# A change to a kernel

A Trainium2 kernel in Tile. Each change is traced through the code before it is run; then its result is given, and at the end why.

## The inputs

From the reference program:

~~~python
D_MODEL = 1024
BATCH = 1
SEQ = 256
DEPTH = 1
CHUNK = 64
D_MIX = 2 * D_MODEL
SSD_WIDTH = D_MIX // 2
SSD_HEAD_DIM = 64
SSD_HEADS = SSD_WIDTH // SSD_HEAD_DIM
SSD_GROUPS = 2
SSD_HPG = SSD_HEADS // SSD_GROUPS
SSD_STATE = 128
SSD_CONV = 4
SSD_CONV_CH = SSD_WIDTH + 2 * SSD_GROUPS * SSD_STATE
SC_WIDTH = D_MIX - SSD_WIDTH
SC_GROUP_DIM = 64
SC_GROUPS = SC_WIDTH // SC_GROUP_DIM
SC_CONV = 3
IN_COLS = SSD_WIDTH + SSD_CONV_CH + SSD_HEADS + 3 * SC_WIDTH
N_EXPERT_GROUPS = 4
EXPERTS_PER_GROUP = 8
N_EXPERTS = N_EXPERT_GROUPS * EXPERTS_PER_GROUP
TOP_K_IN_GROUP = 2
D_FF_EXPERT = D_MODEL // 2
EXPERT_BLOCK = 128
EPS = 1e-6
D_MIX_2 = D_MODEL
D_LRU = D_MIX_2 // 2
LRU_BLOCKS = 8
LRU_BLOCK = D_LRU // LRU_BLOCKS
CONV_WIDTH = 4
LRU_C = 8.0
GLA_HEADS = 4
GLA_DV = (D_MIX_2 - D_LRU) // GLA_HEADS
GLA_DK = GLA_DV // 2
GLA_K = GLA_HEADS * GLA_DK
GLA_V = GLA_HEADS * GLA_DV
GATE_RANK = 16
GATE_TAU = 16.0
D_FF = ((8 * D_MODEL // 3 + 255) // 256) * 256
def setup_inputs(seed=0):
    out = dict(first_inputs(seed))
    for name, value in second_inputs(seed + 1).items():
        if name != "x":
            out[name + "_2"] = value
    return out
def setup_inputs(seed=0):
    import zlib
    import numpy as np
    out = dict(_drawn_inputs(seed))
    spreads = {}
    factors = {'norm1_2': 2.931,
     'lru_ba_2': 42.729,
     'lru_bi_2': 33.63,
     'gla_b_alpha_2': 8.0,
     'gla_norm_2': 6.733,
     'norm2_2': 4.272,
     'final_norm_2': 7.755,
     'conv_b_2': 4.27}
    for name, (base, spread) in spreads.items():
        noise = np.random.default_rng([zlib.crc32(name.encode()), seed]).standard_normal(out[name].shape)
        drawn = base * np.exp(spread * noise) if base else spread * noise
        out[name] = __import__('jax').numpy.asarray(drawn.astype(out[name].dtype))
    for name, factor in factors.items():
        out[name] = (out[name] * factor).astype(out[name].dtype)
    return out
~~~

## The kernel

This version passes the check below. Parts that the changes do not touch are left out, as marked.

~~~python
from collections import deque
from contextlib import ExitStack
import concourse.bass as bass
import concourse.tile as tile
from concourse import mybir
from concourse._compat import with_exitstack
F32 = mybir.dt.float32
F32R = mybir.dt.float32r
I32 = mybir.dt.int32
BF16 = mybir.dt.bfloat16
AF = mybir.ActivationFunctionType
ALU = mybir.AluOpType
AX = mybir.AxisListType
PSUM = bass.MemoryType.PSUM
D = 1024
T = 256
NE = 32
CAP = 32
EPS = 1e-6
# ... lines 20 to 35 left out
def kernel_body(ctx: ExitStack, tc: tile.TileContext, *aps, dbg=None, stage=9):
    nc = tc.nc
    A = dict(zip(_INS, aps))
    out = aps[len(_INS)]
    V, S, P, G = nc.vector, nc.scalar, nc.tensor, nc.gpsimd
# ... lines 41 to 43 left out
    const = ctx.enter_context(tc.tile_pool(name="const", bufs=1, reuse_waits="tile"))
    ring = ctx.enter_context(tc.tile_pool(name="ring", bufs=RING))
    split = ctx.enter_context(tc.tile_pool(name="split", bufs=1, reuse_waits="tile"))
    big = ctx.enter_context(tc.tile_pool(name="big", bufs=1, reuse_waits="tile"))
    ctx.enter_context(tc.manual_schedule())
    small = ctx.enter_context(tc.tile_pool(name="small", bufs=2))
    pa = ctx.enter_context(ExitStack())
    work = pa.enter_context(tc.tile_pool(name="pa", bufs=1, reuse_waits="tile"))
    x_in = A["x"].rearrange("o (a p) d -> p (o a) d", p=128)
    h = big.tile([128, 2, D], F32, name="h")
# ... lines 54 to 56 left out
    G.iota(iot, pattern=[[1, 128]], base=0, channel_multiplier=-1)
    ident = const.tile([128, 128], F32, name="ident")
    V.tensor_scalar(ident, iot, 0.0, None, op0=ALU.is_equal)
    identb = const.tile([128, 128], BF16, name="identb")
    V.tensor_scalar(identb, iot, 0.0, None, op0=ALU.is_equal)
    after = const.tile([128, 128], BF16, name="after")
    V.tensor_scalar(after, iot, 0.0, -1.0e30, op0=ALU.is_lt, op1=ALU.mult)
    strict = const.tile([128, 128], F32, name="strict")
    V.tensor_scalar(strict, iot, 0.0, None, op0=ALU.is_gt)
# ... lines 66 to 68 left out
    def gain_rows(nm, eng=None):
        t = big.tile([128, D], F32, name="gain", tag="gain", bufs=2)
        ap = A[nm]
        (eng or nc.sync).dma_start(t, bass.AP(tensor=ap.tensor, offset=ap.offset, ap=[[0, 128], [1, D]]))
# ... lines 73 to 90 left out
    c_gn = r2.add(vec("gla_norm_2"), 1)
# ... lines 92 to 97 left out
    def more_raw(pool, n):
        raws.update(i=0, pool=pool, n=n)
# ... lines 100 to 103 left out
            return ring.tile(shape, F32, name="raw", tag="raw")
# ... lines 105 to 111 left out
    def raw_rows(ap, k0, n=4):
        t = raw_tile([128, 4, D])
# ... lines 114 to 133 left out
    G.iota(wfirst, pattern=[[-1, NE]], base=NE, channel_multiplier=0, allow_small_or_imprecise_dtypes=True)
    slots = const.tile([128, 128], F32, name="slots")
    G.iota(slots, pattern=[[1, 128]], base=-FAR, channel_multiplier=0, allow_small_or_imprecise_dtypes=True)
    fold = const.tile([64, 32], F32, name="fold")
    cols1 = const.tile([128, 128], F32, name="cols1")
    cols2 = const.tile([128, 128], F32, name="cols2")
# ... lines 140 to 153 left out
    def rsqrt_of(v, y, tmp, steps=3):
        V.tensor_scalar(tmp.bitcast(I32), v.bitcast(I32), 1, None, op0=ALU.logical_shift_right)
        V.tensor_scalar(y.bitcast(I32), tmp.bitcast(I32), -1.0, MAGIC, op0=ALU.mult, op1=ALU.add)
        for _ in range(steps):
            V.scalar_tensor_tensor(tmp, y, -0.5, y, op0=ALU.mult, op1=ALU.mult)
            V.tensor_tensor(tmp, tmp, v, op=ALU.mult)
            V.scalar_tensor_tensor(y, tmp, 1.5, y, op0=ALU.add, op1=ALU.mult)
    def token_rstd(src, scratch):
# ... lines 162 to 166 left out
        V.tensor_scalar(v, ss, 1.0 / D, EPS, op0=ALU.mult, op1=ALU.add)
        y = small.tile([128, 2], F32, name="y")
        tmp = small.tile([128, 2], F32, name="tmp")
        rsqrt_of(v, y, tmp)
# ... lines 171 to 177 left out
        V.tensor_scalar(t.bitcast(I32), v.bitcast(I32), 1, None, op0=ALU.logical_shift_right)
# ... lines 179 to 185 left out
    def to_channels(src, tiles, hi, lo):
        for a, n, _ in HALF:
# ... lines 188 to 192 left out
            S.activation(hi[:, ks, ts], pt, AF.Copy)
            V.tensor_tensor(lo[:, ks, ts], pt, hi[:, ks, ts].bitcast(F32), op=ALU.subtract)
# ... lines 195 to 197 left out
    def across_mm(dg, dst, p):
        P.matmul(p, ones, dg.rearrange("p a b -> p (a b)"), start=True, stop=True)
        S.activation(dst, p, AF.Copy)
    lo_on = [V]
    def hilo(src, shape, bufs=4):
        hi = split.tile([128, 1024], F32R, name="hi", tag="hi", bufs=bufs)
        lo = split.tile([128, 1024], F32R, name="lo", tag="lo", bufs=bufs)
        n = shape[0] * shape[1]
        hv = hi[:, :n].rearrange("p (a b) -> p a b", a=shape[0])
        lv = lo[:, :n].rearrange("p (a b) -> p a b", a=shape[0])
        S.activation(hv, src, AF.Copy)
        lo_on[0].tensor_tensor(lv, src, hv.bitcast(F32), op=ALU.subtract)
# ... lines 210 to 216 left out
    def at(i, f, *args):
        due.setdefault(i, []).append((f, args))
    def later(n, f, *args):
        at(cur[0] + n, f, *args)
    pre = {}
    def at_pre(i, f, *args):
        pre.setdefault(i, []).append((f, args))
    def later_pre(n, f, *args):
        at_pre(cur[0] + n, f, *args)
    def run_units(units, ahead=2, ready=(), pool=lambda i: False):
        n = len(units)
        ready = list(ready)
        while len(ready) < min(ahead, n):
            ready.append(units[len(ready)][0]())
        prev = None
        for i in range(n):
            cur[0] = i
            lo_on[0] = G if pool(i + ahead) else V
            if len(ready) <= i + ahead < n:
                ready.append(units[i + ahead][0]())
            for f, args in pre.pop(i, []):
                f(*args)
            res = units[i][1](ready[i])
            ready[i] = None
            if prev:
                prev()
            for f, args in due.pop(i, []):
                f(*args)
            prev = (lambda f=units[i][2], r=res: f(r)) if units[i][2] else None
        lo_on[0] = V
        cur[0] = n
        if prev:
            prev()
        while due or pre:
            cur[0] = min([*due, *pre])
            for f, args in pre.pop(cur[0], []) + due.pop(cur[0], []):
                f(*args)
# ... lines 254 to 258 left out
        S.activation(u, u, AF.Exp, scale=-1.0)
        for f in log1p_steps(u, dst):
            f()
    def conv_taps(dst, o, w, n):
        S.activation(dst, o, AF.Copy, scale=w(n - 1))
# ... lines 264 to 266 left out
    wg, wu, wd = A["w_gate"][0], A["w_up"][0], A["w_down"][0]
    EW = {}
    eloads = deque((e, m) for e in range(NE) for m in "gud")
    def load_expert():
        if eloads:
            e, m = eloads.popleft()
            if m == "d":
                EW[e, m] = raw_rows(wd[e], 0)
            else:
                t = raw_tile([128, 8, 512])
                nc.sync.dma_start(t, (wg if m == "g" else wu)[e].rearrange("(k p) c -> p k c", p=128))
                EW[e, m] = t
            if not eloads:
                more_raw(None, 0)
        elif skip:
            skip.pop()
        else:
            load_next2()
# ... lines 285 to 291 stand in the diff
            loads2.append((("fo", c // 2), 0))
    loads2.append((("fo", 5), 0))
    def load_next2():
        if loads2:
            nm, c0 = loads2.popleft()
            if nm[0] == "wo":
                R2[nm] = raw_rows(wo2, 4 * nm[1])
            elif nm[0] == "fo":
                R2[nm] = raw_rows(wfo, 4 * nm[1], min(4, NF - 4 * nm[1]))
            elif nm[0] == "fi":
                t = R2[nm] = raw_tile([128, 8, 2, 256])
                for i in range(2):
                    c0 = i * 128 * NF + nm[1] * 256
                    nc.sync.dma_start(t[:, :, i, :], wfi[:, c0:c0 + 256].rearrange("(k p) c -> p k c", p=128))
            else:
                R2[nm] = raw_cols("w_in_2", c0)
    def piece_split(e, j):
        return hilo(EW[e, "g" if j < 4 else "u"][:, 2 * (j % 4):2 * (j % 4) + 2, :], (2, 512))
    wo = A["w_out"][0]
# ... lines 311 to 317 left out
    pend = deque([("bc", 2048), ("xs0", 1024), ("xs1", 1536),
                  ("c0", 3600), ("v0", 4624), ("b0", 2576), ("c1", 4112), ("v1", 5136), ("b1", 3088),
                  ("z0", 0), ("z1", 512), (2, None), (3, None), (0, None), (1, None)])
    def load_next():
        if pend:
            nm, c0 = pend.popleft()
            R[nm] = raw_cols("w_in", c0, 4 if nm == "bc" else 1) if c0 is not None else raw_rows(wo, 4 * nm)
# ... lines 325 to 328 left out
    with ExitStack() as pp:
        psp = pp.enter_context(tc.tile_pool(name="psA0", bufs=1, space=PSUM, reuse_waits="tile"))
        xn = work.tile([128, 2, D], F32, name="xn", tag="xdt")
        norm_rows(xn, h, gmix)
        to_channels([xn[:, a, :] for a in range(2)], lambda a, n: psp.tile([128, 4, 128], F32, name="tp", tag="tp", bufs=4), hnh, hnl)
    ps = psum_a.enter_context(tc.tile_pool(name="psA", bufs=1, space=PSUM, reuse_waits="tile"))
    sums = ps.tile([64, T], F32, name="sums")
    def col_unit(src, c0, after, m=128):
        def sp():
            return hilo(src()[:, :, c0:c0 + m], (8, m))
        def mm(w):
            o = ps.tile([128, T], F32, name="mm", tag="mm", bufs=3)
            for k in range(8):
                mm3(o[:m], w[0][:, k, :], w[1][:, k, :], hnh[:, k, :], hnl[:, k, :], k == 0, k == 7)
            return o
        return sp, mm, after
# ... lines 345 to 355 left out
    def turned(dst_shape, rows):
        n = rows.shape[0]
        pt = ps.tile(dst_shape, F32, name="tp", tag="tp")
# ... lines 359 to 361 left out
    def turned_back(tok, n):
        pt = ps.tile([16, T], F32, name="tp", tag="tp")
# ... lines 364 to 368 left out
    def dt_a():
        S.activation(nega, alog, AF.Exp)
        V.tensor_copy(ts32[0], turned([128, 2, 16], dtx))
        later(1, dt_b)
    def dt_b():
        softplus_parts(ts32[0], ts32[1], ts32[2])
        later(1, dt_c)
    def dt_c():
# ... lines 377 to 379 left out
        later(1, dt_d)
    def dt_d():
# ... lines 382 to 385 left out
        later(1, dt_e)
    def dt_e():
        S.activation(ach[0:16, :], ac, AF.Copy)
        V.tensor_tensor(ach[32:48, :], ac, ach[0:16, :].bitcast(F32), op=ALU.subtract)
# ... lines 390 to 393 left out
    def turn_rows(rows, cols, r0, n):
        tr = ps.tile([128, 128], F32, name="tp", tag="tp")
        P.transpose(tr[:, :n], rows[r0:r0 + n, :], ident[r0:r0 + n, r0:r0 + n])
        V.tensor_copy(cols[:, r0:r0 + n], tr[:, :n])
    def after_xbc(dst, t):
        def f(o):
            acc = work.tile([128, T], F32, name="cacc", bufs=2)
            conv_taps(acc, o, lambda j: cols1[:, c_cw + 12 * j + t:c_cw + 12 * j + t + 1], 4)
            later(1, lambda: S.activation(dst, acc, AF.Silu, bias=cols1[:, c_cb + t:c_cb + t + 1]))
            if t == 11 or t in (3, 7):
                load_next()
        return f
    cb = work.tile([128, 2, 384], F32, name="cb")
    def do_cb(g):
        p = ps.tile([128, 384], F32, name="tp", tag="tp")
        P.matmul(p[:, 0:256], bc[:, g, 0:128], bc[:, 2 + g, :], start=True, stop=True)
        P.matmul(p[:, 256:384], bc[:, g, 128:256], bc[:, 2 + g, 128:256], start=True, stop=True)
        S.activation(cb[:, g, :], p, AF.Copy)
    xdt = {}
    def do_xdt(j):
        if j == 0:
            xdt["t"] = work.tile([128, 2, D], F32, name="xdt", tag="xdt")
        p = ps.tile([128, 2, 128], F32, name="tp", tag="tp")
# ... lines 417 to 423 left out
    def do_decay(j):
        e = work.tile([128, 2, 384], F32, name="ed", bufs=3)
        for i in range(2):
            hd = 2 * j + i
            p = ps.tile([128, 384], F32, name="acb", tag="acb", bufs=2)
            sl = sel[:, hd:hd + 1].to_broadcast([64, 128])
# ... lines 430 to 433 left out
            for b, r in enumerate((2, 4, 3)):
                s = slice(b * 128, (b + 1) * 128)
                S.activation(e[:, i, s], p[:, s], AF.Exp, bias=tmaj[:, r, hd:hd + 1])
# ... lines 437 to 447 left out
    def do_ysq(j):
# ... lines 449 to 455 left out
        later(1, sm)
    def after_z(j):
        def f(o):
            z = work.tile([128, T], F32, name="cacc", bufs=2)
            S.activation(z, o, AF.Silu)
            V.tensor_tensor(xs[:, j, :], xs[:, j, :], z, op=ALU.mult)
            later(1, do_ysq, j)
            if j % 4 == 3:
                load_next()
        return f
    sst = {}
    def rows_rstd(src, n, c, key):
        v = work.tile([16, T], F32, name="rr" + key)
        sst[key] = v
        S.activation(v[:n], src, AF.Copy, scale=1.0 / c)
        def mid():
            V.tensor_scalar(ts32[0][:, :, :n], turned([128, 2, 16], v[:n])[:, :, :n], EPS, None, op0=ALU.add)
            rsqrt_of(ts32[0][:, :, :n], ts32[1][:, :, :n], ts32[2][:, :, :n])
        def end():
            S.activation(v[:n], turned_back(ts32[1], n)[:n], AF.Copy)
        later(1, mid)
        later(2, end)
    def do_ssd_scale(g):
        p = ps.tile([128, T], F32, name="tp", tag="tp")
# ... lines 480 to 483 left out
    def make_selb():
        sst["selb"] = selb = work.tile([16, D], F32, name="selb", tag="bc")
        G.tensor_copy(selb.rearrange("p (h c) -> p h c", h=16),
# ... lines 487 to 496 left out
    def after_c(j):
        def f(o):
            if j % 4 == 0:
                scc["t"] = work.tile([128, 4, T], F32, name="scc", tag="scc")
            S.activation(scc["t"][:, j % 4, :], o, AF.Copy)
            if j % 4 == 3:
                load_next()
        return f
    def after_v(j):
        def f(o):
            u = scc["t"][:, j % 4, :]
            V.tensor_tensor(u, u, o, op=ALU.mult)
            later(1, conv_taps, sc[:, j, :], u,
                  lambda i: cols1[:, c_scw + 8 * i + j:c_scw + 8 * i + j + 1], 3)
            if j % 4 == 3:
                load_next()
        return f
    def after_b(j):
        def f(o):
            V.tensor_tensor(sc[:, j, :], sc[:, j, :], o, op=ALU.mult)
            later(1, do_scsq, j)
            if j % 4 == 3:
                load_next()
        return f
    def do_scsq(j):
# ... lines 522 to 527 left out
        later(1, sm)
# ... lines 529 to 531 left out
    units = [col_unit(src("bc"), t * 128, after_xbc(bc[:, t, :], 8 + t)) for t in range(4)]
    units.append(col_unit(lambda: wdt, 0, after_dt, m=16))
    units += [col_unit(src(f"xs{t // 4}"), (t % 4) * 128, after_xbc(xs[:, t, :], t)) for t in range(8)]
# ... lines 535 to 561 left out
    def split_rows(m, g):
        if g == 0:
            yhi[m] = work.tile([128, 8, T], F32R, name="yhi", tag=("hnh", "xdt")[m])
            if m == 0:
                lo = work.tile([128, 8, T], F32R, name="ylo", tag="hnl")
# ... lines 567 to 573 left out
    def row_unit(k, i):
        def sp():
            return hilo(R[k // 4][:, k % 4:k % 4 + 1, :], (1, D))
        def mm(w):
# ... lines 578 to 618 left out
        G.tensor_tensor(gains[2], gains[2], gains[1], op=ALU.mult)
# ... lines 620 to 627 left out
    mx = mx_stack.enter_context(tc.tile_pool(name="mx", bufs=1, reuse_waits="tile"))
# ... lines 629 to 636 left out
    L = ps.tile([128, 2, 36], F32, name="L", tag="acb", bufs=2)
# ... lines 638 to 643 left out
            pt = ps.tile([128, 4, 128], F32, name="tp", tag=("mm", "tp", "mm", "yp")[2 * a + n], bufs=(3, 1, 3, 1)[2 * a + n])
# ... lines 645 to 694 left out
    og, o1, o2 = t1(4, "og"), t1(NE, "o1"), t1(NE, "o2")
    el, At = t1(NE, "el"), t1(NE, "At")
    gl = L[:, :, 0:4]
# ... lines 698 to 731 left out
        V.tensor_scalar(g1, d, 1.0, None, op0=ALU.add)
        V.tensor_tensor(g1, g1, gw, op=ALU.mult)
        V.reciprocal(g1, g1)
        V.tensor_tensor(g2, g1, d, op=ALU.mult)
# ... lines 736 to 740 left out
    with ExitStack() as pp:
# ... lines 742 to 767 left out
        V.tensor_tensor(ex, gl, bcl(mg, 4), op=ALU.subtract)
        V.tensor_tensor(d, m2, m1, op=ALU.subtract)
        HS = {}
        def gather(g, hf):
# ... lines 772 to 785 left out
            S.activation(xv[:, :, :, 0:32], src, AF.Copy)
            V.tensor_tensor(xv[:, :, :, 32:64], src, xv[:, :, :, 0:32].bitcast(F32), op=ALU.subtract)
        P1, PY = {}, {}
        def piece(e, j):
            x0 = 64 * (e % 4)
            def mm(w):
# ... lines 792 to 800 left out
            return (lambda: piece_split(e, j)), mm, None
        def evac(e, i):
            t = mx.tile([64, 512], F32, name=f"p1s{i}")
            S.activation(t, P1[e, i], AF.Copy)
            P1[e, i] = t
        def turn(e):
# ... lines 807 to 811 left out
            sg = mx.tile([128, 4, 32], F32, name="sg", bufs=1)
            S.activation(sg, p[:, :, 0:32], AF.Silu)
            HS[e] = mx.tile([128, 4, 32], F32, name="hs", bufs=1)
            V.tensor_tensor(HS[e], sg, p[:, :, 32:64], op=ALU.mult)
# ... lines 816 to 825 left out
        def y_out(g):
            yh = split.tile([128, D], F32R, name="hi", tag="hi", bufs=4)
            yl = split.tile([128, D], F32R, name="lo", tag="lo", bufs=4)
            gs = CT[g][1]
            for n in range(2):
                ns = slice(n * 512, (n + 1) * 512)
                S.activation(yh[:, ns], PY[g][n], AF.Copy, scale=gs)
                V.scalar_tensor_tensor(yl[:, ns], PY[g][n], gs, yh[:, ns].bitcast(F32), op0=ALU.mult, op1=ALU.subtract)
            ysb[g] = yh, yl
        def combine(g, a, after=None):
# ... lines 836 to 843 left out
        def overflow():
            mr_stack.close()
            over = nc.values_load(cmax[0:1, 0:1], min_val=0, max_val=T)
            with tc.If(over > CAP), ExitStack() as ov:
                op_ = ov.enter_context(tc.tile_pool(name="ov", bufs=1))
                ow = ov.enter_context(tc.tile_pool(name="ow", bufs=2))
                def block(e, base):
# ... lines 851 to 870 left out
                    for nm, w in (("og", wg), ("ou", wu)):
# ... lines 872 to 880 left out
                    sg = op_.tile([128, 512], F32, name="osg")
                    S.activation(sg, pgu[0], AF.Silu)
                    V.tensor_tensor(sg, sg, pgu[1], op=ALU.mult)
                    p = ps.tile([128, 4, 128], F32, name="gp", tag="gp")
                    for f in range(4):
                        P.transpose(p[:, f, :], sg[:, f * 128:(f + 1) * 128], ident)
                    ht = op_.tile([128, 4, 128], F32, name="oht")
                    V.tensor_copy(ht, p)
                    y = op_.tile([128, D], F32, name="oy")
# ... lines 890 to 914 left out
        X2, early2 = {}, []
        def pools2():
            hn = ctx.enter_context(tc.tile_pool(name="hn", bufs=1, side="right", reuse_waits="tile"))
            X2["pool"] = ExitStack()
            xc = X2["pool"].enter_context(tc.tile_pool(name="xc", bufs=1, side="right", reuse_waits="tile"))
            X2["hi"], X2["lo"] = [hn.tile([128, 8, T], F32R, name=f"hn{i}") for i in "hl"]
            X2["g"], X2["x"] = [xc.tile([128, 2, D], F32, name=n) for n in ("g2", "xn2")]
            X2["sh"], X2["sg"] = [small.tile([128, 2, 2], F32, name=f"s{i}") for i in "hg"]
        def start2(a, n, ns):
            (V if a else G).tensor_tensor(X2["x"][:, a, ns], h[:, a, ns], gains[2][:, ns], op=ALU.mult)
            if not a:
                S.activation(X2["g"][:, a, ns], h[:, a, ns], AF.Square, accum_out=X2["sh"][:, a, n:n + 1])
        def split2(n):
            for _ in range(n):
                early2.append(hilo(*([(wz2, (8, 16))] + [(R2["kq"][:, :, 256 + j * 128:384 + j * 128], (8, 128))
                                                         for j in range(2)])[len(early2)]))
# ... lines 931 to 933 left out
        ps = pp.enter_context(tc.tile_pool(name="psE", bufs=1, space=PSUM, reuse_waits="tile"))
# ... lines 935 to 944 left out
        for e in range(NE):
            b = 8 * (e + 1)
            at(b - 4, evac, e, 0)
            at(b, evac, e, 1)
# ... lines 949 to 960 left out
        run_units([piece(e, j) for e in range(NE) for j in range(8)], ready=early)
        split2(1)
        to_channels([X2["x"][:, a, :] for a in range(2)], lambda a, n: ps.tile([128, 4, 128], F32, name="tp", tag=("p1", "p1", "p2", "gp")[2 * a + n],
                                                  bufs=(2, 2, 1, 1)[2 * a + n]), X2["hi"], X2["lo"])
        g2 = X2["g"]
        for a, n, ns in HALF:
            if a:
                S.activation(g2[:, a, ns], h[:, a, ns], AF.Square, accum_out=X2["sh"][:, a, n:n + 1])
        for a, n, ns in HALF:
            G.tensor_tensor(g2[:, a, ns], h[:, a, ns], gains[1][:, ns], op=ALU.mult)
            S.activation(X2["x"][:, a, ns], g2[:, a, ns], AF.Square, accum_out=X2["sg"][:, a, n:n + 1])
# ... lines 972 to 974 left out
    if stage == 2:
        X2["pool"].close()
        return
    with ExitStack() as pc:
        hnh, hnl = X2["hi"], X2["lo"]
        gains += [gain_rows("norm2_2", nc.gpsimd), gain_rows("final_norm_2", nc.gpsimd)]
        mix = ExitStack()
        mw = mix.enter_context(tc.tile_pool(name="mw", bufs=1, reuse_waits="tile"))
        rsb = mw.tile([128, T], F32, name="rsb")
        v1, v2, y1, y2, t2 = [small.tile([128, 2], F32, name=f"w{i}") for i in range(5)]
        dg = mw.tile([128, 2, 128], F32, name="dg", tag="sq2", bufs=2)
        def scales2():
            V.tensor_tensor(v1, X2["sh"][:, :, 0], X2["sh"][:, :, 1], op=ALU.add)
            V.tensor_tensor(v2, X2["sg"][:, :, 0], X2["sg"][:, :, 1], op=ALU.add)
            V.tensor_scalar(v1, v1, 1.0 / D, EPS, op0=ALU.mult, op1=ALU.add)
            V.tensor_scalar(t2, v1, EPS, None, op0=ALU.mult)
            V.scalar_tensor_tensor(v2, v2, 1.0 / D, t2, op0=ALU.mult, op1=ALU.add)
            rstd_chain(v2, y2, t2)
            across(y2, dg)
        def rows2_():
            rstd_chain(v1, y1, t2)
            for a in range(2):
                V.tensor_scalar(h[:, a, :], X2["g"][:, a, :], y1[:, a:a + 1], None, op0=ALU.mult)
            dump("x2", h)
        psm = ExitStack()
        ps = psm.enter_context(tc.tile_pool(name="psC", bufs=1, space=PSUM, reuse_waits="tile"))
        def buf(name, tag=None, dt=F32):
            return mw.tile([128, 4, T], dt, name=name, tag=tag or name)
        wab = [mw.tile([128, 4, 128], F32, name=f"wab{i}", tag=f"wab{i}") for i in range(2)]
        for t, src_ in zip(wab, (wa2, wi2)):
            G.memset(t, 0.0)
            for s in range(2):
                r = slice(s * 64, (s + 1) * 64)
                G.tensor_copy(t[r, :, r], src_[r])
        diag = mw.tile([128, 128], F32, name="diag")
        G.memset(diag, 0.0)
        for s in range(2):
            G.memset(diag[s * 64:(s + 1) * 64, s * 64:(s + 1) * 64], 1.0)
        cmask = mw.tile([128, T], F32, name="cmask")
        G.memset(cmask, 1.0)
        G.memset(cmask.rearrange("p (c t) -> p c t", c=4)[:, :, 0:1], 0.0)
# ... lines 1016 to 1025 stand in the diff
            def f(o):
                def w(j):
                    return cols2[:, c_cw2 + 4 * j + t:c_cw2 + 4 * j + t + 1]
                a = xf[:, t, :]
                x = rg[:, t, :]
                V.tensor_tensor(x, o, rsb, op=ALU.mult)
                def first():
                    S.activation(a, x, AF.Identity, scale=w(3), bias=cols2[:, c_cb2 + t:c_cb2 + t + 1])
                def rest():
                    for j in (2, 1, 0):
                        s = 3 - j
# ... lines 1037 to 1051 stand in the diff
            G.tensor_tensor(ix[:, t, :], ix[:, t, :], xf[:, t, :], op=ALU.mult)
        def lru_exp():
# ... lines 1054 to 1080 stand in the diff
        eb = mw.tile([128, 2, 4], F32, name="eb")
        c4 = "p j (c t) -> p j c t"
# ... lines 1083 to 1103 stand in the diff
                V.tensor_tensor_scan(zu[:, j, :], cmask, zb[:, j, :], 0.0, op0=ALU.mult, op1=ALU.add)
            bv = zu.rearrange(c4, c=4)
            be = bv[:, :, :, 63:64]
            V.tensor_tensor(za.rearrange(c4, c=4), be.to_broadcast([128, 2, 4, 64]), bv, op=ALU.subtract)
            later(1, lambda: [S.activation(za, za, AF.Exp, scale=1.0 / 16),
                              S.activation(eb.unsqueeze(3), be, AF.Exp, scale=1.0 / 16)])
            later(2, kq_decay)
        def kq_decay():
            V.tensor_tensor(kd, kd, za, op=ALU.mult)
            V.tensor_tensor(qd.rearrange(c4, c=4), qs.rearrange(c4, c=4),
                            eb.unsqueeze(3).to_broadcast([128, 2, 4, 64]), op=ALU.mult)
        def after_k(j):
            return lambda o: V.tensor_tensor(kd[:, j, :], o, rsb, op=ALU.mult)
        def after_q(j):
            def f(o):
                V.scalar_tensor_tensor(qs[:, j, :], o, 0.125, rsb, op0=ALU.mult, op1=ALU.mult)
                if j == 1:
                    load_next2()
            return f
        def k_turn():
            p = ps.tile([128, 2, 256], F32, name="tp", tag="tp")
            for a in range(2):
# ... lines 1126 to 1132 stand in the diff
            def mm(w):
                if i == 0:
                    Z["v"] = [ps.tile([128, 512], F32, name="op", tag="op", bufs=2) for _ in range(2)]
                for a in range(2):
                    ts = slice(a * 128, (a + 1) * 128)
                    for kk in range(2):
                        k = 2 * i + kk
                        P.matmul(Z["v"][a], hnh[:, k, ts], w[0][:, kk, :], start=(k == 0), stop=False)
                        P.matmul(Z["v"][a], hnh[:, k, ts], w[1][:, kk, :], start=False, stop=False)
                        P.matmul(Z["v"][a], hnl[:, k, ts], w[0][:, kk, :], start=False, stop=(k == 7))
            def af(_):
                for a in range(2):
                    S.activation(vt[:, a, :], Z["v"][a], AF.Copy, scale=y2[:, a:a + 1])
                load_next2()
# ... lines 1147 to 1155 stand in the diff
                         vt[r, c // 2, hd * 128:(hd + 1) * 128], start=True, stop=True)
            def fin():
                if c == 0:
                    V.tensor_copy(st[1], p)
                else:
# ... lines 1161 to 1189 stand in the diff
            for a in range(2):
                P.matmul(p[:, a * 128:(a + 1) * 128], vt[:, a, hd * 128:(hd + 1) * 128], sT[a][:, hd, :],
                         start=(a == 0), stop=False)
            for c in range(1, 4):
                P.matmul(p[:, c * 64:(c + 1) * 64], st[c][r, j, :], qd[r, j, c * 64:(c + 1) * 64],
                         start=False, stop=(c == 3))
# ... lines 1196 to 1208 stand in the diff
            S.activation(Z["nv"], Z["ss"], AF.Copy, scale=1.0 / 128)
        def gla_norm1():
# ... lines 1211 to 1234 stand in the diff
            if k == 0:
                for i, (a, n, _) in enumerate(HALF):
                    po[a, n] = ps.tile([128, 512], F32, name="po", tag=tags[i], bufs=3 if tags[i] == "mm" else 2)
            for a in range(2):
                ts = slice(a * 128, (a + 1) * 128)
                for n in range(2):
                    ns = slice(n * 512, (n + 1) * 512)
# ... lines 1242 to 1251 stand in the diff
        def src2(nm):
            return lambda: R2[nm]
# ... lines 1254 to 1284 stand in the diff
        at(4, more_bufs)
# ... lines 1286 to 1293 stand in the diff
        to_channels(x3, lambda a, n: ps.tile([128, 4, 128], F32, name="tp", tag=("tp", "tq", "ss", "mm")[2 * a + n],
                                             bufs=(1, 1, 1, 3)[2 * a + n]), hnh, hnl)
        psm.close()
        mix.close()
        dump("x3", h)
        late = pc.enter_context(tc.tile_pool(name="late", bufs=1, reuse_waits="tile"))
        xn = late.tile([128, 2, D], F32, name="xn3")
        rsb = late.tile([128, T], F32, name="rsb3")
        dg = late.tile([128, 2, 128], F32, name="dg3")
        junk = late.tile([128, 512], F32, name="junk")
        def squares():
            for a, n, ns in HALF:
                S.activation(junk, h[:, a, ns], AF.Square, accum_out=X2["sh"][:, a, n:n + 1])
        def mean_rstd():
            V.tensor_tensor(v1, X2["sh"][:, :, 0], X2["sh"][:, :, 1], op=ALU.add)
            V.tensor_scalar(v1, v1, 1.0 / D, EPS, op0=ALU.mult, op1=ALU.add)
            rstd_chain(v1, y1, t2)
        squares()
        with ExitStack() as pp:
            ps = pp.enter_context(tc.tile_pool(name="psF", bufs=1, space=PSUM, reuse_waits="tile"))
            sgf, actf = {}, {}
            def gate_unit(f):
                def after(o):
                    t = sgf[f] = late.tile([128, T], F32, name="sgf", bufs=3)
                    V.tensor_tensor(t, o, rsb, op=ALU.mult)
                    def silu():
                        S.activation(t, t, AF.Silu)
                        G.tensor_tensor(t, t, rsb, op=ALU.mult)
                    later(1, silu)
                return col_unit(lambda: R2["fi", f // 2][:, :, 0, :], (f % 2) * 128,
                                after if f else lambda o: later(1, after, o))
            def up_unit(f):
                def after(o):
                    later(1, gated, o)
                    if f % 2 == 1:
                        load_next2()
                def gated(o):
                    t = sgf.pop(f)
                    V.tensor_tensor(t, t, o, op=ALU.mult)
                    later(1, act_split, f, t)
                return col_unit(lambda: R2["fi", f // 2][:, :, 1, :], (f % 2) * 128,
                                after if f else lambda o: later(1, after, o))
            def act_split(f, t):
                hi = late.tile([128, T], F32R, name="ah", bufs=5)
                lo = late.tile([128, T], F32R, name="al", bufs=5)
                S.activation(hi, t, AF.Copy)
                V.tensor_tensor(lo, t, hi.bitcast(F32), op=ALU.subtract)
                actf[f] = hi, lo
            def out_unit(f):
                def mm(w):
                    rows_mm(f, NF, *actf.pop(f), w, ("po", "po", "pp", "pp"))
                    if f % 4 == 3:
                        load_next2()
                return (lambda: hilo(R2["fo", f // 4][:, f % 4:f % 4 + 1, :], (1, D))), mm, None
            units = []
            for f in range(NF):
                units += [gate_unit(f), up_unit(f)]
                if f >= 3:
                    units.append(out_unit(f - 3))
            units += [out_unit(NF - 3), out_unit(NF - 2), out_unit(NF - 1)]
            at(0, lambda: [mean_rstd(), across(y1, dg)])
            at_pre(2, lambda: across_mm(dg, rsb, ps.tile([128, T], F32, name="rsp", tag="rsp")))
            run_units(units, ready=early3)
            for a, n, ns in HALF:
                V.tensor_tensor(h[:, a, ns], h[:, a, ns], po[a, n], op=ALU.add)
                G.tensor_tensor(xn[:, a, ns], h[:, a, ns], gains[4][:, ns], op=ALU.mult)
# ... lines 1360 to 1362 left out
        for a, n, ns in HALF:
            if n == 0:
                S.activation(xn[:, a, ns], xn[:, a, ns], AF.Copy, scale=y1[:, a:a + 1])
# ... lines 1366 to 1374 left out
def kernel(**inputs):
# ... lines 1376 to 1382 left out
    for name in _INS:
        a = _np.ascontiguousarray(inputs[name])
        arrays[f"in_{name}_dram"] = a
        args.append(nc.dram_tensor(f"in_{name}_dram", a.shape, _mybir.dt.from_np(a.dtype), kind="ExternalInput").ap())
    for i, (shape, dtype) in enumerate(_OUTS):
        dt = _mybir.dt.from_np(_np.dtype(dtype))
        args.append(nc.dram_tensor(f"out_{i}_dram", shape, dt, kind="ExternalOutput").ap())
# ... lines 1390 to 1393 left out
~~~

## The check

Each version is built for the chip and then run in the instruction-level simulator with its race detector on. The run must end, and the outputs must be finite and agree with the reference within bounds. A version can fail by a data race, a semaphore race, a deadlock, NaN or inf, wrong values, a read of memory that it has not written, or a refusal by the build. The simulator fills memory that was never written with NaN and refuses most reads of bytes that still belong to an earlier tile. Tile gives a tile its slot at its first write; tiles of one tag take their slots in the order in which the code first writes them, while other ready work may be reordered; a deadlock over slots is found when the kernel is built.

## Change 1, to the kernel above

~~~diff
--- before.py
+++ after.py
@@ -285,7 +285,7 @@
     wo2, wfi, wfo = A["w_out_2"][0], A["w_ffn_in_2"][0], A["w_ffn_out_2"][0]
     skip = [0, 0]
     R2 = {}
-    loads2 = deque([("kq", 1024), ("lx", 0), ("v", 1536), ("lg", 512), ("g", 2048), (("wo", 0), 0), (("wo", 1), 0)])
+    loads2 = deque([("kq", 1024), ("v", 1536), ("lx", 0), ("g", 2048), ("lg", 512), (("wo", 1), 0), (("wo", 0), 0)])
     for c in range(11):
         loads2.append((("fi", c), 0))
         if c % 2 == 1:
@@ -1016,10 +1016,10 @@
         xf, rg, ix = [buf(n) for n in ("xf", "rg", "ix")]
         al = s2 = gl = vt = None
         def more_bufs():
-            nonlocal al, s2, gl, vt
+            nonlocal al, s2, vt
             X2["pool"].close()
             mw2 = mix.enter_context(tc.tile_pool(name="mw2", bufs=1, side="right", reuse_waits="tile"))
-            al, s2, gl, vt = [mw2.tile([128, 4, T], F32, name=n, tag=n) for n in ("al", "s2", "gl", "vt")]
+            al, s2, vt = [mw2.tile([128, 4, T], F32, name=n, tag=n) for n in ("al", "s2", "vt")]
             vt = vt.rearrange("p (a c) t -> p a (c t)", a=2)
             X2["mw2"] = mw2
         def after_lx(t):
@@ -1037,15 +1037,15 @@
                         V.scalar_tensor_tensor(a[:, s:], x[:, :T - s], w(j), a[:, s:], op0=ALU.mult, op1=ALU.add)
                 later(1, first)
                 later(1, rest)
-                later(2, gate_mm, t)
+                later_pre(3, gate_mm, t)
                 if t == 3:
                     load_next2()
             return f
         def gate_mm(t):
-            p = ps.tile([128, 2, T], F32, name="tp", tag=("tp", "tq")[t % 2])
+            p = ps.tile([128, 2, T], F32, name="tp", tag="tq")
             for i in range(2):
                 P.matmul(p[:, i, :], wab[i][:, t, :], xf[:, t, :], start=True, stop=True)
-            later(1, gate_act, t, p)
+            later(0, gate_act, t, p)
         def gate_act(t, p):
             for i, (dst, c) in enumerate(((rg, c_ba), (ix, c_bi))):
                 S.activation(dst[:, t, :], p[:, i, :], AF.Sigmoid, bias=cols2[:, c + t:c + t + 1])
@@ -1054,27 +1054,32 @@
             for t in range(4):
                 S.activation(al[:, t, :], rg[:, t, :], AF.Exp, scale=sp8[:, 4 + t:5 + t])
                 S.activation(rg[:, t, :], rg[:, t, :], AF.Tanh, scale=sp8[:, t:t + 1])
-        def lru_sqrt():
-            V.tensor_tensor(s2, al, al, op=ALU.mult)
+            G.tensor_tensor(s2, al, al, op=ALU.mult)
+        def lru_q():
             V.scalar_tensor_tensor(s2, s2, 1.0, rg, op0=ALU.add, op1=ALU.mult)
+        def lru_u():
             S.activation(s2, s2, AF.Sqrt)
-        def lru_u():
             G.tensor_tensor(s2, s2, ix, op=ALU.mult)
         def lru_scan(t):
             V.tensor_tensor_scan(rg[:, t, :], al[:, t, :], s2[:, t, :], 0.0, op0=ALU.mult, op1=ALU.add)
         act = {}
         def after_lg(t):
             def f(o):
+                nonlocal gl
+                if t == 0:
+                    gl = X2["mw2"].tile([128, 4, T], F32, name="gl", tag="gl")
                 V.tensor_tensor(gl[:, t, :], o, rsb, op=ALU.mult)
-                later(1, lambda: S.activation(gl[:, t, :], gl[:, t, :], AF.Gelu_apprx_tanh))
                 if t == 3:
                     load_next2()
             return f
+        def lru_gelu():
+            S.activation(gl, gl, AF.Gelu_apprx_tanh)
         def lru_out(t):
             if t == 0:
                 act["lh"], act["ll"] = [X2["mw2"].tile([128, 4, T], F32R, name="l" + n, tag=n) for n in ("al", "s2")]
             V.tensor_tensor(gl[:, t, :], gl[:, t, :], rg[:, t, :], op=ALU.mult)
             S.activation(act["lh"][:, t, :], gl[:, t, :], AF.Copy)
+        def lru_lo(t):
             V.tensor_tensor(act["ll"][:, t, :], gl[:, t, :], act["lh"][:, t, :].bitcast(F32), op=ALU.subtract)
         zs = mw.tile([16, T], F32, name="zs", tag="zs")
         zb, zu, za, kd, qs, qd = [mw.tile([128, 2, T], F32, name=n, tag=n) for n in ("zb", "zu", "za", "kd", "qs", "qd")]
@@ -1083,21 +1088,21 @@
         Z = {}
         def after_z(o):
             later(1, lambda: V.tensor_tensor(zs, o[:16], rsb[:16], op=ALU.mult))
-            later(2, zf)
+            later_pre(2, zf)
         def zf():
             Z["p"] = p = ps.tile([128, 2, T], F32, name="tp", tag="tp")
             for j in range(2):
                 P.matmul(p[:, j, :], wal[:, j * 128:(j + 1) * 128], zs, start=True, stop=True)
-            later(1, zexp)
+            later(0, zexp)
         def zexp():
             for j in range(2):
                 V.tensor_scalar(zb[:, j, :], Z["p"][:, j, :], cols2[:, c_gb + j:c_gb + j + 1], None, op0=ALU.add)
             S.activation(zu, zb, AF.Abs)
             S.activation(zu, zu, AF.Exp, scale=-1.0)
             poly = log1p_steps(zu, za)
-            for i in range(3):
-                later(1 + i, lambda fs=poly[4 * i:4 * i + 4]: [f() for f in fs])
-            later(4, la)
+            for i, (b, e) in enumerate(((0, 3), (3, 6), (6, 8), (8, 10))):
+                later(1 + i, lambda fs=poly[b:e]: [f() for f in fs])
+            later(5, la)
         def la():
             V.scalar_tensor_tensor(zb, zb, 0.0, za, op0=ALU.min, op1=ALU.subtract)
             for j in range(2):
@@ -1126,7 +1131,7 @@
                 for j in range(2):
                     P.transpose(p[:, a, j * 128:(j + 1) * 128], kd[:, j, a * 128:(a + 1) * 128], ident)
             Z["kdt"] = mw.tile([128, 2, T], F32, name="kdt", tag="zb")
-            later(1, V.tensor_copy, Z["kdt"], p)
+            later(0, V.tensor_copy, Z["kdt"], p)
         def v_unit(i):
             def sp():
                 return hilo(R2["v"][:, 2 * i:2 * i + 2, :], (2, 512))
@@ -1147,9 +1152,9 @@
             return sp, mm, af if i == 3 else None
         st = [None] + [mw.tile([128, 2, 128], F32, name=f"st{c}") for c in range(1, 4)]
         sT = {}
-        def update(c, tag):
+        def update(c):
             r = slice((c % 2) * 64, (c % 2) * 64 + 64)
-            p = ps.tile([128, 2, 128], F32, name="tp", tag=tag)
+            p = ps.tile([128, 2, 128], F32, name="tp", tag="tp")
             for hd in range(4):
                 o0 = (hd % 2) * 64
                 P.matmul(p[o0:o0 + 64, hd // 2, :], Z["kdt"][r, c // 2, hd * 64:(hd + 1) * 64],
@@ -1161,29 +1166,37 @@
                     for j in range(2):
                         V.scalar_tensor_tensor(st[c + 1][:, j, :], st[c][:, j, :], eb[:, j, c:c + 1], p[:, j, :],
                                                op0=ALU.mult, op1=ALU.add)
-            later(1, fin)
+            later(0, fin)
         def scores(a):
-            sT[a] = mw.tile([128, 4, 128], F32, name="sT", tag=f"wab{a}")
+            if a == 0:
+                t = X2["mw2"].tile([128, 8, 128], F32, name="sT", tag="gl")
+                sT.update({i: t[:, 4 * i:4 * i + 4, :] for i in range(2)})
             ts = slice(a * 128, (a + 1) * 128)
             for s in range(2):
                 p = ps.tile([128, 2, 128], F32, name="sc", tag=("tq", "ss")[s])
                 r = slice(s * 64, s * 64 + 64)
                 for j in range(2):
                     P.matmul(p[:, j, :], kd[r, j, ts], qs[r, j, ts], start=True, stop=True)
-                later(1, lambda p=p, s=s: V.tensor_tensor(sT[a][:, s::2, :], p,
+                later(0, lambda p=p, s=s: V.tensor_tensor(sT[a][:, s::2, :], p,
                                                           diag[:, None, :].to_broadcast([128, 2, 128]), op=ALU.mult))
         def after_g(hd):
             def f(o):
-                if hd == 0:
-                    Z["sg"] = buf("sg", "ix")
-                V.tensor_tensor(Z["sg"][:, hd, :], o, rsb, op=ALU.mult)
-                later(1, lambda: S.activation(Z["sg"][:, hd, :], Z["sg"][:, hd, :], AF.Silu))
+                if hd % 2 == 0:
+                    Z["sg", hd // 2] = mw.tile([128, 2, T], F32, name="sg", tag=("zu", "za")[hd // 2])
+                V.tensor_tensor(Z["sg", hd // 2][:, hd % 2, :], o, rsb, op=ALU.mult)
                 if hd == 3:
                     load_next2()
             return f
+        def g_silu():
+            for i in range(2):
+                S.activation(Z["sg", i], Z["sg", i], AF.Silu)
+        def og_gate():
+            for i in range(2):
+                o = Z["og", i]
+                G.tensor_tensor(o, o, Z["sg", i], op=ALU.mult)
         def attend(hd):
-            if hd == 0:
-                Z["og"] = buf("og", "xf")
+            if hd % 2 == 0:
+                Z["og", hd // 2] = mw.tile([128, 2, T], F32, name="og", tag=("zb", "kd")[hd // 2])
             r = slice((hd % 2) * 64, (hd % 2) * 64 + 64)
             j = hd // 2
             p = ps.tile([128, T], F32, name="op", tag="op", bufs=2)
@@ -1196,13 +1209,13 @@
             sq = mw.tile([128, T], F32, name="sq2", bufs=2)
             def evac():
                 S.activation(sq, p, AF.Square)
-                V.tensor_scalar(Z["og"][:, hd, :], p, cols2[:, c_gn:c_gn + 1], None, op0=ALU.mult)
+                V.tensor_scalar(Z["og", hd // 2][:, hd % 2, :], p, cols2[:, c_gn:c_gn + 1], None, op0=ALU.mult)
             def sums_():
                 if hd == 0:
                     Z["ss"] = ps.tile([4, T], F32, name="ss", tag="ss")
                 P.matmul(Z["ss"], col4[:, 3 - hd:7 - hd], sq, start=(hd == 0), stop=(hd == 3))
-            later(1, evac)
-            later(2, sums_)
+            later(0, evac)
+            later_pre(1, sums_)
         n3 = [mw.tile([128, 2, 4], F32, name=f"n{i}") for i in range(3)]
         def gla_norm0():
             Z["nv"] = mw.tile([4, T], F32, name="nv", tag="zs")
@@ -1211,24 +1224,30 @@
             p = ps.tile([128, 2, 4], F32, name="tp", tag="tp")
             for b in range(2):
                 P.transpose(p[:, b, :], Z["nv"][:, b * 128:(b + 1) * 128], ident[:4, :4])
-            V.tensor_scalar(n3[0], p, EPS, None, op0=ALU.add)
-            rsqrt_of(*n3)
+            def fin():
+                V.tensor_scalar(n3[0], p, EPS, None, op0=ALU.add)
+                rsqrt_of(*n3)
+            later(0, fin)
         def gla_norm2():
             p = ps.tile([4, T], F32, name="tp", tag="tp")
             for b in range(2):
                 P.transpose(p[:, b * 128:(b + 1) * 128], n3[1][:, b, :], ident)
-            S.activation(Z["nv"], p, AF.Copy)
+            later(0, lambda: S.activation(Z["nv"], p, AF.Copy))
         def gla_scale(i):
-            p = ps.tile([128, 2, T], F32, name="bn", tag=("tp", "tq")[i])
+            Z["bn", i] = p = ps.tile([128, 2, T], F32, name="bn", tag=("tp", "tq")[i])
             for n in range(2):
                 hd = 2 * i + n
                 P.matmul(p[:, n, :], ident[:4, hd:hd + 1].to_broadcast([4, 128]), Z["nv"], start=True, stop=True)
-            o = Z["og"][:, 2 * i:2 * i + 2, :]
-            V.tensor_tensor(o, o, p, op=ALU.mult)
-        def gla_split():
-            act["gh"], act["gl"] = buf("gh", "rg", F32R), buf("gl_", "ix", F32R)
-            S.activation(act["gh"], Z["og"], AF.Copy)
-            V.tensor_tensor(act["gl"], Z["og"], act["gh"].bitcast(F32), op=ALU.subtract)
+        def gla_split(i):
+            o = Z["og", i]
+            V.tensor_tensor(o, o, Z["bn", i], op=ALU.mult)
+            if i == 0:
+                act["gh"] = buf("gh", "xf", F32R)
+            hi = act["gh"][:, 2 * i:2 * i + 2, :]
+            lo = mw.tile([128, 2, T], F32R, name="gl_", tag=("wab0", "wab1")[i])
+            S.activation(hi, o, AF.Copy)
+            V.tensor_tensor(lo, o, hi.bitcast(F32), op=ALU.subtract)
+            act[i] = hi, lo
         po = {}
         def rows_mm(k, n_k, a_hi, a_lo, w, tags=None):
             wh, wl = w
@@ -1242,10 +1261,14 @@
                     P.matmul(po[a, n], a_hi[:, ts], wh[:, 0, ns], start=(k == 0), stop=False)
                     P.matmul(po[a, n], a_hi[:, ts], wl[:, 0, ns], start=False, stop=False)
                     P.matmul(po[a, n], a_lo[:, ts], wh[:, 0, ns], start=False, stop=(k == n_k - 1))
-        def row_unit2(k):
+        def row_unit2(i):
+            k = (i + 4) % 8
             def mm(w):
-                hi, lo = (act["lh"], act["ll"]) if k < 4 else (act["gh"], act["gl"])
-                rows_mm(k, 8, hi[:, k % 4, :], lo[:, k % 4, :], w, ("op", "op", "mm", "mm"))
+                if k < 4:
+                    hi, lo = [act[n][:, k, :] for n in ("lh", "ll")]
+                else:
+                    hi, lo = [t[:, k % 2, :] for t in act[k // 2 - 2]]
+                rows_mm(i, 8, hi, lo, w, ("op", "op", "mm", "mm"))
                 if k % 4 == 3:
                     load_next2()
             return (lambda: hilo(R2["wo", k // 4][:, k % 4:k % 4 + 1, :], (1, D))), mm, None
@@ -1254,31 +1277,34 @@
         units = [col_unit(lambda: wz2, 0, after_z, m=16)]
         units += [col_unit(src2("kq"), 256 + j * 128, after_k(j)) for j in range(2)]
         units += [col_unit(src2("kq"), j * 128, after_q(j)) for j in range(2)]
+        units += [v_unit(i) for i in range(4)]
         units += [col_unit(src2("lx"), t * 128, after_lx(t)) for t in range(4)]
-        units += [v_unit(i) for i in range(4)]
+        units += [col_unit(src2("g"), t * 128, after_g(t)) for t in range(4)]
         units += [col_unit(src2("lg"), t * 128, after_lg(t)) for t in range(4)]
-        units += [col_unit(src2("g"), t * 128, after_g(t)) for t in range(4)]
-        units += [row_unit2(k) for k in range(8)]
-        at(11, k_turn)
-        at(13, lru_exp)
-        at(12, scores, 0)
-        at(14, lru_sqrt)
-        at(13, scores, 1)
-        at(15, lru_u)
-        at(14, update, 0, "tp")
-        at(14, update, 1, "tq")
-        at(15, update, 2, "tp")
+        units += [row_unit2(i) for i in range(8)]
+        at_pre(11, k_turn)
+        at_pre(11, scores, 0)
+        at_pre(12, scores, 1)
+        for c in range(3):
+            at_pre(12 + c, update, c)
+        for hd in range(4):
+            at_pre(15 + hd // 2, attend, hd)
+        at(17, gla_norm0)
+        at_pre(18, gla_norm1)
+        at_pre(19, gla_norm2)
+        at(18, g_silu)
+        at(19, og_gate)
+        for i in range(2):
+            at_pre(20, gla_scale, i)
+            at(20, gla_split, i)
+        at(17, lru_exp)
+        at(18, lru_q)
+        at(19, lru_u)
         for t in range(4):
-            at(16 + t // 2, lru_scan, t)
-            at(18 + t, lru_out, t)
-            at(17 + t // 2, attend, t)
-        at(23, lambda: G.tensor_tensor(Z["og"], Z["og"], Z["sg"], op=ALU.mult))
-        at(21, gla_norm0)
-        at(22, gla_norm1)
-        at(23, gla_norm2)
-        at(24, gla_scale, 0)
-        at(24, gla_scale, 1)
-        at(24, gla_split)
+            at(20 + t // 2, lru_scan, t)
+            at(23, lru_out, t)
+            at(24, lru_lo, t)
+        at(22, lru_gelu)
         at(0, scales2)
         at_pre(2, lambda: across_mm(dg, rsb, ps.tile([128, T], F32, name="rsp", tag="tq")))
         at(3, rows2_)
@@ -1286,8 +1312,8 @@
         early3 = []
         for j in range(2):
             at(len(units) - 2 + j, lambda j=j: early3.append(hilo(R2["fi", 0][:, :, j, 0:128], (8, 128))))
-        run_units(units, ready=early2, pool=lambda i: i in (6, 8, 10, 12))
-        x3 = [X2["mw2"].tile([128, D], F32, name="x3", tag=n) for n in ("al", "s2")]
+        run_units(units, ready=early2, pool=lambda i: i in (6, 8, 10, 12, 14, 16))
+        x3 = [X2["mw2"].tile([128, D], F32, name="x3", tag=n) for n in ("gl", "vt")]
         for a, n, ns in HALF:
             V.tensor_tensor(h[:, a, ns], h[:, a, ns], po[a, n], op=ALU.add)
             (V if a else G).tensor_tensor(x3[a][:, ns], h[:, a, ns], gains[3][:, ns], op=ALU.mult)
~~~

### Trace

1. The diff, hunk by hunk.
 - `loads2`: the order becomes kq, v, lx, g, lg, wo1, wo0 on ring tag "raw".
 - `more_bufs`: drops `gl`; `al`, `s2`, `vt` stay in `mw2`.
 - `after_lx`/`gate_mm`/`gate_act`: `later_pre(3)`, PSUM tag "tq" only, `later(0)`.
 - LRU: `s2` square moves to Pool; `lru_q`, `lru_gelu`, `lru_lo` are split out and the Sqrt moves into `lru_u`; `gl` is allocated in `after_lg`.
 - z path: `later_pre(2, zf)`, `later(0, zexp)`, slices 3,3,2,2.
 - `k_turn`, `update`, `scores`: `later(0)`; update on "tp"; sT is one [128,8,128] tile on tag "gl".
 - `after_g`, `g_silu`, `og_gate`, `attend`: sg on zu/za, og on zb/kd.
 - GLA norm: evacuations deferred; `gh` on xf, `gl_` on wab0/wab1.
 - `row_unit2`: k=(i+4)%8.
 - Unit order and `at` tables change; pool set gains 14 and 16; x3 goes on gl/vt.

2. Positions. Unit 0 is z, 1-2 k, 3-4 q, 5-8 v, 9-12 lx, 13-16 g, 17-20 lg, 21-28 rows. Iteration i runs the split of i+2, `pre[i]`, the mm of i, the after of i-1, then `due[i]`.

3. Can `later(0)` be lost? `due.pop(i, [])` runs once, so a `later(0)` from a due callback would slip to the tail. Callers are `gate_mm` (pre 13-16), `zf` (pre 3), `k_turn` and `scores` (pre 11, 12), `update` (pre 12-14), `attend` (pre 15, 16), `gla_norm1` and `gla_norm2` (pre 18, 19). All are entered from `pre`, before the pop.

4. Loads. `load_next2` fires at iterations 5, 9, 13, 17, 21, 24 and 28, as it did before. Splits first need v at 3, lx at 7, g at 11, lg at 15, wo1 at 19, wo0 at 23: the same iterations at which the 2nd to 7th entries were needed before. The queue order equals the use order, so ring slots free in order. `R2["fi", 0]` is still needed at 27.

5. z path. `after_z` runs at 1; zs is written in due 2, after `across_mm` in pre 2 writes rsb; `zf` pre 3; `zexp` due 3; poly at 4,5,6,7; `la` at 8. Unit 0's `o` is one of three "mm" slots and is read in due 2, before unit 3 takes its slot. Do the slices cover `log1p_steps`? They cover ten; the old ones covered up to twelve. The body of `log1p_steps` is among the left-out lines, so the list length stays undecided.

6. k and scores. `la` sends exp to due 9 and `kq_decay` to due 10; `k_turn` and `scores(0)` are in pre 11. kdt on tag zb: zb was last read by the scan at 8. sT's first write is due 11, and `mw2` opened at 4. `sT[a]` is `t[:, 4a:4a+4, :]`, which `s::2` fills with heads s and s+2. "tq" and "ss" are evacuated in due 11 before `scores(1)` in pre 12.

7. update. c=0,1,2 in pre 12,13,14 on "tp", fins in the same iteration's due: st1, st2, st3 exist after 12, 13, 14. "tp" was freed by the kdt copy in due 11.

8. attend. Heads 0,1 are in pre 15, 2,3 in pre 16. vt is written by `af` at 9 and st3 at 14. "op" has two slots: Z["v"] leaves at 9, heads 0,1 are evacuated in due 15, heads 2,3 reuse them. sq2 has two slots: `sums_` 0,1 run in pre 16 and the third sq is first written in due 16, so the reader precedes it. `sums_` 2,3 are in pre 17 and `gla_norm0` due 17. start is hd 0 and stop hd 3, and "ss" stays alone in its bank between them; the Trainium skill says a first matmul clears the has-written bits of its bank, and no other tile holds that bank.

9. Lifetimes for og and sg. og0 on zb is written in due 15, after `update(2)` read kdt in pre 14. og1 on kd is written in due 16; kd's last read is `scores(1)` at 12. sg0 on zu is written at 14; zu's last read is the eb exp at 9. sg1 on za is written at 16; za ends at 10. `g_silu` at 18 follows the last `after_g` at 17; `og_gate` at 19 follows it. Its Pool operands are SBUF only.

10. Norm. `gla_norm1` pre 18 reads nv from due 17; fin due 18; `gla_norm2` pre 19, nv copied in due 19; `gla_scale` pre 20 uses "tp" and "tq". Is "tq" free? `gate_mm(3)` is pre 16, read in due 16. `gla_split` due 20 takes gh on xf, last read in `gate_act(3)` at 16, and wab0/wab1, last read in pre 16. 2*256 floats equal wab's 4*128.

11. LRU. `after_lx(t)` runs at 10+t, first and rest in due 11+t, `gate_mm` pre 13+t, `gate_act` due 13+t. For t=3 that is 16; `lru_exp` follows at 17. Pool writes s2=al*al at 17, `lru_q` at 18 uses the tanh in rg, `lru_u` at 19 takes sqrt and multiplies by ix, scans come at 20 and 21. The arithmetic is the former one.

12. gl. `nonlocal gl` in f binds the outer name set by `al = s2 = gl = vt = None`. The tile is first written at 18; sT was last read by attend in pre 16. `lru_gelu` at 22 follows the last write at 21. `lru_out` at 23 takes al and s2, read until scan 3 at 21; `lru_lo` at 24 fills `ll`. The name `gl` is not read between 4 and 18.

13. Rows. i=0 at unit 21 gives k=4: `act[0]`, column 0. k=5 gives column 1, k=6,7 `act[1]`. All exist after 20. i=4 at unit 25 gives k=0 with lh/ll done at 23/24. The last, i=7, gives k=3. `rows_mm(i, 8, ...)` opens at i=0 and stops at i=7. At unit 21 "mm" holds only unit 20's output, leaving two of three slots for po; "op" is free since 16. Weight row k pairs with activation k.

14. Tail. x3 on gl and vt: gl is last read at 24, vt at 16, so lh and ll under al and s2 stay intact to unit 28. The sizes are 4 KiB per partition each. `to_channels` takes tp, tq, ss and the third mm slot, free beside po's two. PSUM is tp, tq, ss, two op and three mm: eight banks, unchanged. SBUF tags are unchanged in size, so no space sum is needed.

15. Pool `lo_on` for units 14 and 16 subtracts from a ring tile and `hv`, both SBUF, which Pool can reach.

16. Weighing. The riskiest new access is gl landing on sT's bytes; it is closed by attend in pre 16 preceding the write at 18. The one open point is the unseen length of the log1p list; nothing printed contradicts ten. No printed line gives a fault, so the version should pass.

Verdict before the run: it passes the check (chance of passing: 88 in 100).

### Result

The version passed the check.

## Why change 1 passed

A near version deadlocked:

~~~text
DeadlockException: Deadlock detected!
Tile sT_6898 (needed by I-6936, InstTensorTensor from kernel.py::1175) is waiting for a slot of tag 'wab0' of pool 'mw' (bufs=1); all of that tag's slots are held by wab0_6510.
Tile sc_6943 (needed by I-6944, InstMatmult from kernel.py::1174) is waiting for a slot of tag 'tq' of pool 'psC' (bufs=1); all of that tag's slots are held by sc_6899.
Tile raw_7230 (needed by I-7231, InstDMACopy from kernel.py::305) is waiting for a slot of tag 'raw' (without tag= or offset=, a tile's tag is its name) of pool 'ring' (bufs=5); all of that tag's slots are held by raw_6385, raw_6418, raw_6760, raw_6852, raw_7025.
[cut]
~~~

From that version to this one (the hunks that bear on the fault; 2 others are left out):

~~~diff
--- before.py
+++ after.py
@@ -1017,8 +1017,8 @@
         al = s2 = gl = vt = None
         def more_bufs():
-            nonlocal al, s2, gl, vt
+            nonlocal al, s2, vt
             X2["pool"].close()
             mw2 = mix.enter_context(tc.tile_pool(name="mw2", bufs=1, side="right", reuse_waits="tile"))
-            al, s2, gl, vt = [mw2.tile([128, 4, T], F32, name=n, tag=n) for n in ("al", "s2", "gl", "vt")]
+            al, s2, vt = [mw2.tile([128, 4, T], F32, name=n, tag=n) for n in ("al", "s2", "vt")]
             vt = vt.rearrange("p (a c) t -> p a (c t)", a=2)
             X2["mw2"] = mw2
@@ -1066,4 +1066,7 @@
         def after_lg(t):
             def f(o):
+                nonlocal gl
+                if t == 0:
+                    gl = X2["mw2"].tile([128, 4, T], F32, name="gl", tag="gl")
                 V.tensor_tensor(gl[:, t, :], o, rsb, op=ALU.mult)
                 if t == 3:
@@ -1166,5 +1169,7 @@
             later(0, fin)
         def scores(a):
-            sT[a] = mw.tile([128, 4, 128], F32, name="sT", tag=f"wab{a}")
+            if a == 0:
+                t = X2["mw2"].tile([128, 8, 128], F32, name="sT", tag="gl")
+                sT.update({i: t[:, 4 * i:4 * i + 4, :] for i in range(2)})
             ts = slice(a * 128, (a + 1) * 128)
             for s in range(2):
@@ -1205,5 +1210,5 @@
             def evac():
                 S.activation(sq, p, AF.Square)
-                V.tensor_scalar(Z["og"][:, hd, :], p, cols2[:, c_gn:c_gn + 1], None, op0=ALU.mult)
+                V.tensor_scalar(Z["og", hd // 2][:, hd % 2, :], p, cols2[:, c_gn:c_gn + 1], None, op0=ALU.mult)
             def sums_():
                 if hd == 0:
~~~

The easiest place to break is where `scores` puts `sT`. Its first write is the masked copy in due 11. `gate_mm` reads `wab[i][:, t, :]` in pre 13 to pre 16, so the `wab` tiles are live until then.

The near version used `tag=f"wab{a}"` with bufs=1. Its message says `sT_6898`, needed by I-6936, waits for `wab0_6510`, while `sc_6943`, needed by the matmul I-6944, waits for the `tq` slot of `sc_6899`. The code closes the ring: `sc_6899` is freed only by the copy into `sT`, that copy needs `wab0`, and the remaining `wab0` readers are `gate_mm` matmuls that come after `scores(1)` and also take `tq`. The `raw` wait is likely a consequence.

The passing line is `t = X2["mw2"].tile([128, 8, 128], F32, name="sT", tag="gl")`. The `gl` data is first written at 18, after `attend(3)` read `sT` in pre 16, and it is created in `after_lg`. The rule, from the stated Tile behaviour and the message, is that a tile gets its slot at first write and waits until the holder's last accesses are done.

The line that places `og` in the near version is not printed; if `og` was still on `xf`, as before the change, it had the same shape: first write in due 15, but `gate_mm(3)` and `gate_act(3)` still read `xf` at 16. The tags `("zb", "kd")` avoid it. That fault alone was not run.

On a chip. No chip run of this version is shown, and a pass in the simulator leaves that open.

The trace in hindsight. The forecast was right. Steps 6, 10 and 12 decided it: `sT` is first written in due 11, `wab` is last read in pre 16, and `sT` is last read in pre 16 before `gl` is written at 18. Step 9 placed `og` on `zb` and `kd` after their last reads at 14 and 12. The trace never joined the due 11 write to the `wab` readers, which is the ring that the near run shows. Step 5 rested on the left-out body of `log1p_steps`; the pass makes a list longer than ten that matters unlikely, but does not print its length.

To carry over. When a reschedule moves a first write earlier onto a bufs=1 tag, list every remaining read of the tag's present holder, and check that none is queued behind an instruction whose slot is freed only by that write.
